# A change to a kernel

A Trainium2 kernel in raw Bass. Each change is traced through the code before it is run; then its result is given, and at the end why.

## The inputs

From the reference program:

~~~python
D_MODEL = 1024
BATCH = 1
SEQ = 512
DEPTH = 1
HEAD_DIM = 64
ATTN_HEADS = 8
ATTN_W = ATTN_HEADS * HEAD_DIM
CONV_W = 256
MEM_HEADS = 4
MEM_W = MEM_HEADS * HEAD_DIM
MIX_W = ATTN_W + CONV_W + MEM_W
N_MEM = 256
DILATED_PATTERNS = ((128, 1), (512, 4), (2048, 16))
ROPE_THETA = 500000.0
ROT_DIM = HEAD_DIM // 4
CONV_K = 31
FFN_CONV_K = 3
D_FF = 2816
IN_COLS = 3 * ATTN_W + 2 * CONV_W + MEM_W
SPLITS = (ATTN_W, 2 * ATTN_W, 3 * ATTN_W, 3 * ATTN_W + 2 * CONV_W)
NORM_EPS = 1e-6
NEG_INF = -1e30
DEPTH_2 = 2
FOX_HEADS = 8
NSA_HEADS = 8
NSA_KV_HEADS = 2
NSA_GROUP = NSA_HEADS // NSA_KV_HEADS
CMP_BLOCK = 32
CMP_STRIDE = 16
CMP_HIDDEN = 4 * HEAD_DIM
SEL_BLOCK = 64
SEL_TOPK = 16
WINDOW = 512
Q_BLOCK = 128
ROPE_DIM = HEAD_DIM // 4
D_FF_2 = 4 * D_MODEL
RMS_EPS = 1e-6
FORGET_BIAS_INIT = 3.0
FORCE_SCORE = 1e6
NEG_BIG = -1e30
FOX_W = FOX_HEADS * HEAD_DIM
NSA_W = NSA_HEADS * HEAD_DIM
KV_W = NSA_KV_HEADS * HEAD_DIM
D_IN = sum(SPLITS_2)
def setup_inputs(seed=0):
    out = dict(first_inputs(seed))
    for name, value in second_inputs(seed + 1).items():
        if name != "x":
            out[name + "_2"] = value
    return out
def setup_inputs(seed=0):
    import zlib
    import numpy as np
    out = dict(_drawn_inputs(seed))
    spreads = {}
    factors = {'mix_norm_g': 6.98,
     'mem_norm_g': 8.0,
     'q_norm_g': 8.0,
     'k_norm_g': 8.0,
     'mq_norm_g': 8.0,
     'mk_norm_g': 8.0,
     'conv_dw_b': 4.167,
     'conv_ln_g': 6.126,
     'conv_ln_b': 7.287,
     'ffn_norm_g': 3.717,
     'ffn_dw_b': 3.722,
     'norm_mix_2': 7.44,
     'b_forget_2': 5.378,
     'cmp_pos_2': 8.0,
     'cmp_b1_2': 8.0,
     'cmp_b2_2': 8.0,
     'norm_mlp_2': 3.831,
     'norm_final_2': 2.867}
    for name, (base, spread) in spreads.items():
        noise = np.random.default_rng([zlib.crc32(name.encode()), seed]).standard_normal(out[name].shape)
        drawn = base * np.exp(spread * noise) if base else spread * noise
        out[name] = __import__('jax').numpy.asarray(drawn.astype(out[name].dtype))
    for name, factor in factors.items():
        out[name] = (out[name] * factor).astype(out[name].dtype)
    return out
~~~

## The kernel

This version passes the check below. Parts that the changes do not touch are left out, as marked.

~~~python
import numpy as np
import concourse.bass as bass
from concourse import mybir
from contextlib import ExitStack
P = 128
S = 512
D = 1024
DC = D // P
HD = 64
NMEM = 256
CONV_K, CONV_W = 31, 256
HALO = CONV_K // 2
FF1, FF2 = 2816, 4096
LAYERS = 2
CMP_LEN, CMP_STEP = 32, 16
NCMP = (S - CMP_LEN) // CMP_STEP + 1
EPS = 1e-6
BIG = 1e30
TT = S // P
RING = 3
B_IN1, B_OUT1, B_UP1, B_DOWN1 = 0, 22, 30, 74
DOWN1_BLOCKS = 3
B_L = B_DOWN1 + DC * DOWN1_BLOCKS
IN1_ORDER = [("ga", 0), ("gg", 0), ("ga", 1), ("gg", 1), ("v", 0), ("q", 0), ("k", 0), ("v", 1), ("q", 1), ("k", 1),
             ("km", 0), ("q", 2), ("k", 2), ("km", 1), ("q", 3), ("k", 3), ("vm", 0), ("qm", 0), ("v", 2), ("qm", 1),
             ("vm", 1), ("v", 3)]
IN1_TAPS = {5: 5, 6: 3, 7: 3, 8: 6, 9: 3, 10: 3, 11: 5, 12: 3, 13: 3, 14: 5, 15: 3, 16: 3, 17: 6, 18: 5, 19: 6}
IN2, TURNS, GATES, BOTH, OUT2, UPDOWN = 0, 7, 31, 47, 55, 63
LAYER_BLOCKS = UPDOWN + 64
NBLOCKS = B_L + LAYERS * LAYER_BLOCKS
_PAR = [("mix_g", 8), ("mem_g", 8), ("q_g", 1), ("k_g", 1), ("mq_g", 1), ("mk_g", 1), ("inv_freq", 1),
# ... lines 32 to 41 left out
NPAR = _at
EARLY = PAR["ffn_g"][0]
def build(nc, xT, memT, positions, wstream, params, fconst, bconst, lncount, trig2, out):
    dt = mybir.dt
    f32, f32r, bf16 = dt.float32, dt.float32r, dt.bfloat16
    ALU, ACT, AX = mybir.AluOpType, mybir.ActivationFunctionType, mybir.AxisListType
    ctx = ExitStack()
    with ctx:
        KIB = 1024
        base = 16512
        def at(name, shape, dtype, offset):
            return nc.alloc_sbuf_tensor_at(name, [P, *shape], dtype, offset=base + offset)
        def sem(name):
            return ctx.enter_context(nc.semaphore(name))
# ... lines 56 to 61 left out
        R = 84 * KIB
        T = R + 88 * KIB
# ... lines 64 to 74 left out
        sqm = at("sqm", [2, NMEM], f32, R + 83 * KIB)
        accm = at("accm", [NMEM], f32, R + 85 * KIB)
        conv_acc = at("conv_acc", [2, S], f32, R + 47 * KIB)
        lnc = at("lnc", [TT, S], f32, R + 67 * KIB)
        srow = at("srow", [4, S], f32, R + 51 * KIB)
        vt1 = at("vt1", [2, S], f32, R + 75 * KIB)
        cos1 = at("cos1", [S], f32, R + 79 * KIB)
        sin1 = at("sin1", [S], f32, R + 81 * KIB)
        mem_x = at("mem_x", [DC, NMEM], f32, R)
        mn_hi = at("mn_hi", [DC, NMEM], f32r, R + 51 * KIB)
        mn_lo = at("mn_lo", [DC, NMEM], f32r, R + 59 * KIB)
        angle = at("angle", [3, 32], f32, R + 32 * KIB)
        pos_i = at("pos_i", [32], dt.int32, R + 33 * KIB)
        pos_f = at("pos_f", [32], f32, R + 34 * KIB)
        trig = at("trig", [2, 32], f32, R + 35 * KIB)
# ... lines 90 to 101 left out
        gates = at("gates", [TT, 24], f32, R + 50 * KIB + 512)
# ... lines 103 to 131 left out
        prow = at("prow", [4, S], f32, T)
# ... lines 133 to 135 left out
        Q = T + 16 * KIB
# ... lines 137 to 140 left out
        bc = at("bc", [2 * P + 4 * 248 + 8 * P], bf16, Q)
# ... lines 142 to 144 left out
        cols = at("cols", [4, 64], f32, Q + 32)
        cmpc = at("cmpc", [4, TT, 8], f32, Q + 32 + 1024)
# ... lines 147 to 155 left out
        def pcol(name, i=0, n=1):
            a = PAR[name][0] + i
            return par[:, a:a + n]
        ps = [ctx.enter_context(nc.psum_tensor(f"bank{i}", [P, S], f32)) for i in range(8)]
# ... lines 160 to 162 left out
        mem_loaded, par_loaded, mask_loaded, pos_loaded, lnc_loaded = (
            sem(n) for n in ("mem_loaded", "par_loaded", "mask_loaded", "pos_loaded", "lnc_loaded"))
        norm_sq, norm_sum, norm_rt, norm_hi, norm_lo = (
            sem(n) for n in ("norm_sq", "norm_sum", "norm_rt", "norm_hi", "norm_lo"))
        par_early, fc_loaded, norm_cols = sem("par_early"), sem("fc_loaded"), sem("norm_cols")
        norm_acc, norm_ri, norm_row = sem("norm_acc"), sem("norm_ri"), sem("norm_row")
# ... lines 169 to 176 left out
        trig_angle, trig_filled, trig_packed, trig_ready = (
            sem(n) for n in ("trig_angle", "trig_filled", "trig_packed", "trig_ready"))
        norm_gx = sem("norm_gx")
        scored, row_min, row_exp, p_scaled, p_turned, p_kept, pv_done = (
            sem(n) for n in ("scored", "row_min", "row_exp", "p_scaled", "p_turned", "p_kept",
                             "pv_done"))
        conv_taps, ln_sum, ln_centred, ln_sq, ln_rt, ln_full, ln_hi, ln_lo = (
            sem(n) for n in ("conv_taps", "ln_sum", "ln_centred", "ln_sq", "ln_rt", "ln_full", "ln_hi", "ln_lo"))
# ... lines 185 to 197 left out
        TAKER = {"q": "dve", "k": "dve", "qm": "act", "km": "act", "v": "act", "vm": "act", "ga": "dve",
# ... lines 199 to 201 left out
        def tile(kind, i, block, n, bank=None):
            who = TAKER[kind]
            taken[who] += 1
            tiles.append((kind, i, block, n, len(tiles) % 4 if bank is None else bank, who, taken[who]))
            return len(tiles) - 1
        IN1 = []
        for n, (kind, i) in enumerate(IN1_ORDER):
            IN1.append(tile(kind, i, B_IN1 + n, 1, n if n < 4 else (n - 4) % 3))
        QK = {t: e for e, t in enumerate(t for t in IN1 if tiles[t][0] in ("q", "k", "qm", "km"))}
        ROPE = {t: n for n, t in enumerate(t for t in IN1 if tiles[t][0] in ("q", "k"))}
        TURNED = {t: n for n, t in enumerate(t for t in IN1 if tiles[t][0] in ("v", "vm"))}
        def tokens(t):
            return NMEM if tiles[t][0] in ("km", "vm") else S
        OUT1 = [tile("add", m, B_OUT1 + m, 1) for m in range(DC)]
        UP1 = [tile(("fg", "fu")[i % 2], i // 2, B_UP1 + i, 1) for i in range(44)]
        DN1 = [tile("add", m, B_DOWN1 + DOWN1_BLOCKS * m, DOWN1_BLOCKS) for m in range(DC)]
# ... lines 218 to 220 left out
        V_SEQ = {4: 0, 5: 1, 0: 2, 1: 3, 2: 4, 3: 5}
        LIN = []
# ... lines 223 to 230 left out
            ph["gates"] = [tile("sig", n, o + GATES + n, 1, 3) for n in range(16)]
# ... lines 232 to 237 left out
                ph[f"down{half}"] = [tile("add", m, u + 16 + 2 * m, 2) for m in range(DC)]
            LIN.append(ph)
        def idx_of_rope(t):
            return tiles[t][1] + (4 if tiles[t][0] == "kr" else 0)
        def filled(t):
            return tiles[t][2] + tiles[t][3]
        def took(t):
            return (act_took if tiles[t][5] == "act" else dve_took), tiles[t][6]
        def first_sq(c):
            return sq[:, 0, :] if c == 0 else sq[:, 1, :] if c == DC - 1 else ps[6 + c % 2][:, :]
        NORM_AFTER = {2: OUT1, 3: DN1, 4: LIN[0]["out"], 5: LIN[0]["down1"], 6: LIN[1]["out"], 7: LIN[1]["down1"]}
        SCALED = {}
        for t in IN1[0:4] + UP1 + [t for ph in LIN for t in ph["in"] if tiles[t][0] in ("gate", "kz", "cmp", "v")]:
            SCALED[t] = len(SCALED) + 1
        NORM_G = {0: "mix_g", 1: "mem_g", 2: "ffn_g", 3: "norm_mix0", 4: "norm_mlp0", 5: "norm_mix1",
                  6: "norm_mlp1", 7: "norm_final"}
        T_ORDER = (0, 2, 1, 3)
        U1 = ([("b1", 2 * p + r, t) for p in range(4) for t in range(TT) for r in range(2)]
              + [("mem", 2 * p + r, t) for p in range(2) for t in range(TT) for r in range(2)])
        UF = [("fox", 2 * p + r, t) for p in range(4) for t in T_ORDER for r in range(2)]
        UN = [(k, p + 4 * r, t) for p in range(4) for t in T_ORDER for k in ("sel", "win") for r in range(2)]
        units, FIRST = list(U1), {"b1": 0}
# ... lines 260 to 264 left out
        NU = len(units)
        def width(u):
            kind, _, t = units[u][:3]
            return S if kind == "b1" else NMEM if kind == "mem" else P * (t + 1)
        LIN_OF = {FIRST["fox", l]: l for l in range(LAYERS)}
        GATED = ("sel", "win")
        def col_of(u):
            return (u + 16) % 64
        def s_bank(u):
            first = (2, 7, 0, 1) if units[u][3:] == (0,) else (0, 1, 2, 7)
            return ps[first[u % 4]]
        def output(u):
            kind, h, t = units[u][:3]
            cols_ = slice(t * P, (t + 1) * P)
            if kind in ("b1", "mem"):
                c = h // 2 + (6 if kind == "mem" else 0)
                return mix_hi[:, c, cols_], mix_lo[:, c, cols_]
            if kind == "fox":
                return ya_hi[:, h // 2, cols_], ya_lo[:, h // 2, cols_]
            return yn_hi[:, h % 4, cols_], yn_lo[:, h % 4, cols_]
        def outputs_before(u):
            return sum(1 for v in range(0, u, 2) if units[v][0] != "sel")
        RUNS = [(RING, B_L + TURNS), (B_L + TURNS + 24, B_L + LAYER_BLOCKS + TURNS),
# ... lines 288 to 290 left out
        def _(sp):
            sp.dma_start(w_raw[:, 0, :], wstream[0]).then_inc(w_loaded[0], 16)
            for n in range(4):
                sp.dma_start(x[:, 2 * n:2 * n + 2, :], xT[:, 2 * n:2 * n + 2, :]).then_inc(x_loaded[n], 16)
            for s in range(1, RING):
                sp.dma_start(w_raw[:, s, :], wstream[s]).then_inc(w_loaded[s], 16)
            sp.dma_start(mem_x[:, :, :], memT).then_inc(mem_loaded, 16)
            def load(slot, b, unsplit_before=False):
                if unsplit_before:
                    sp.wait_ge(blocks_done, b + (1 - RING))
                else:
                    sp.wait_ge(w_split, b + (1 - RING))
                sp.dma_start(w_raw[:, slot, :], wstream[b]).then_inc(w_loaded[slot], 16)
            for b0, b1 in RUNS:
                with sp.Fori(0, (b1 - b0) // RING) as turn:
                    for j in range(RING):
                        load((b0 + j) % RING, turn * RING + (b0 + j))
                for b in range(b0 + (b1 - b0) // RING * RING, b1):
# ... lines 309 to 315 left out
            def split(slot, loads, b, first=False):
                pool.wait_ge(w_loaded[slot], loads * 16)
                if not first:
                    pool.wait_ge(blocks_done, b + (1 - RING))
                nc.gpsimd.tensor_tensor(w_hi[:, slot, :], w_raw[:, slot, :], zeros,
                                        ALU.add).then_inc(w_rounded, 1)
                pool.wait_ge(w_rounded, b + 1)
                nc.gpsimd.tensor_tensor(w_lo[:, slot, :], w_raw[:, slot, :], w_hi[:, slot, :].bitcast(f32),
                                        ALU.subtract).then_inc(w_split, 1)
# ... lines 325 to 331 left out
            def split_run(b0, b1):
                with pool.Fori(0, (b1 - b0) // RING) as turn:
                    for j in range(RING):
                        split((b0 + j) % RING, turn + ((b0 + j) // RING + 1), turn * RING + (b0 + j))
                for b in range(b0 + (b1 - b0) // RING * RING, b1):
                    split(b % RING, b // RING + 1, b)
# ... lines 338 to 351 left out
        def _(pe):
# ... lines 353 to 404 left out
            def norm_spread(n, cols_=S):
                pe.wait_ge(norm_ri, max(n, 1))
                for t in range(cols_ // P):
                    col = ri[:, t:t + 1]
                    mm = nc.tensor.matmul(ps[7][:, t * P:(t + 1) * P], bass.AP(col.tensor, col.offset, [col.ap[0], [0, P]]),
                                          ident, start=True, stop=True)
                mm.then_inc(norm_row, 1)
            def norm(n):
                norm_mean(n)
                norm_spread(n)
            def linear_pair(ta, tb, ready, n=None):
                for c in range(DC):
                    linear(ta, hn_hi, hn_lo, S, DC, ready, part=(c, c + 1))
                    linear(tb, hn_hi, hn_lo, S, DC, part=(c, c + 1))
                    if n is not None and c == 3:
                        norm_mean(n)
                if n is not None:
                    norm_spread(n)
            def turn_tile(src, bank, n, rows=P):
                for t in range(n):
                    mm = nc.tensor.transpose(ps[bank][:, t * rows:(t + 1) * rows], src[0:rows, t * P:(t + 1) * P],
                                             ident[0:rows, 0:rows])
                return mm
            def rotate(n, src, cols_=S):
                if 0 < n <= len(ROPE):
                    pe.wait_ge(rope_sum, n)
                elif n:
                    pe.wait_ge(roped, n - len(ROPE))
                nc.tensor.matmul(ps[5][:, 0:cols_], rot, src, start=True, stop=True).then_inc(rotated, 1)
            def scores(i, u0, freed):
                kind, w = units[i][0], width(i)
                for u in (i, i + 1):
                    _, h, t = units[u][:3]
                    if u - u0 < 4:
                        pe.wait_ge(*freed[u - u0])
                    else:
                        pe.wait_ge(row_min if units[u - 4][0] == "b1" else row_exp, u - 3)
                    if kind == "fox":
                        nc.tensor.matmul(s_bank(u)[:, 0:w], headsel[0:96, h, :], c3[0:96, 0:w], start=True, stop=False)
# ... lines 444 to 459 left out
            def turn(j, u0):
                for u in (j, j + 1):
                    pe.wait_ge(p_scaled, u + 1)
                    if u - 2 >= u0:
                        pe.wait_ge(p_kept, u - 1)
                    for c in range(width(u) // P):
                        mm = nc.tensor.transpose(ps[4 + u % 2][:, c * P:(c + 1) * P],
                                                 prow[:, u % 4, c * P:(c + 1) * P], ident)
                    mm.then_inc(p_turned, 1)
# ... lines 469 to 496 left out
            def attend(u0, u1, freed, gates_from=None, gate_tiles=()):
                for i in range(u0, u1 + 6, 2):
                    gated_ = gates_from is not None and i >= gates_from
                    if gated_ and u0 <= i - 4 < u1:
                        turn(i - 4, u0)
                    if u0 < i < u1:
                        if units[i] == ("mem", 0, 0):
                            pe.wait_ge(qk_final, len(QK))
                        scores(i, u0, freed)
                    if not gated_ and u0 <= i - 4 < u1:
                        turn(i - 4, u0)
                    if i - 6 >= u0:
                        if i - 6 == gates_from:
                            pe.wait_ge(cmp_kept, 2 * (LIN_OF[u0] + 1))
                        values(i - 6)
                    if i < u1 and gated_:
                        for u in (i, i + 1):
                            t = units[u][2]
                            nc.tensor.matmul(s_bank(u)[:, t * P:width(u)], identb, causal, start=False,
                                             stop=True).then_inc(scored, 1)
                    for n in (i, i + 1):
                        if u0 == 0:
                            between1(n)
                        elif n < gates_from:
                            compressed(u0, n - u0)
                        elif n < u1:
                            c = 2 * (n - gates_from)
                            if c == 0:
                                pe.wait_ge(c_kept, TT * (LIN_OF[u0] + 1))
                            linear(gate_tiles[c // 8], hn_hi, hn_lo, S, DC, part=(c % 8, c % 8 + 2))
            def conv_mean():
                pe.wait_ge(conv_taps, 2 * CONV_K)
                for c in range(2):
                    mm = nc.tensor.matmul(ps[3][:, :], mean256, conv_acc[:, c, :], start=c == 0, stop=c == 1)
                mm.then_inc(ln_sum, 1)
            def conv_variance():
                pe.wait_ge(ln_sq, 2)
                for t in range(TT):
                    for c in range(2):
                        mm = nc.tensor.matmul(ps[3][:, t:t + 1], sqc[:, c, t * P:(t + 1) * P], mean256[:, 0:1],
                                              start=c == 0, stop=c == 1)
                mm.then_inc(ln_sum, 1)
            def between1(i):
                if i == 4:
                    pe.wait_ge(ln_ri, 1)
                    for t in range(TT):
                        col = lni[:, t:t + 1]
                        mm = nc.tensor.matmul(ps[3][:, t * P:(t + 1) * P],
                                              bass.AP(col.tensor, col.offset, [col.ap[0], [0, P]]), ident,
                                              start=True, stop=True)
                    mm.then_inc(ln_row, 1)
# ... lines 548 to 567 left out
            for i in range(len(IN1) + 2):
# ... lines 569 to 596 left out
                if 0 <= i - 1 < len(IN1):
# ... lines 598 to 610 left out
                    if t in TURNED:
                        pe.wait_ge(*took(t))
                        if TURNED[t]:
                            pe.wait_ge(v_kept, TURNED[t])
                        turn_tile(vt1[:, TURNED[t] % 2, :], 6, w // P).then_inc(v_turned, 1)
                if 0 <= i - 2 < len(IN1) and IN1[i - 2] in QK:
                    t = IN1[i - 2]
                    e = QK[t]
# ... lines 619 to 731 left out
        def _(act):
            A = nc.scalar.activation
            act.dma_start(par[:, 0:EARLY], params[:, 0:EARLY]).then_inc(par_early, 16)
            act.dma_start(fc[:, :], fconst).then_inc(fc_loaded, 16)
            def norm_first(n, src, hi):
                for c in range(DC):
                    if n == 0 and c % 2 == 0:
                        act.wait_ge(x_loaded[c // 2], 16)
                    if n == 0 and c == 0:
                        act.wait_ge(par_early, 16)
                    A(hi[:, c, :], src[:, c, :], ACT.Identity, scale=pcol(NORM_G[n], c)).then_inc(norm_hi, 1)
                    if n == 0 and c % 2 == 1:
                        if c > 1:
                            act.wait_ge(norm_lo, c - 1)
                        A(ps[5][:, :], src[:, c, :], ACT.Identity, scale=pcol(NORM_G[n], c)).then_inc(norm_gx, 1)
            def norm_first_squares(n, src):
                for c in range(DC):
                    if n == 0 and c >= 3:
                        act.wait_ge(norm_acc, c - 2)
                    elif n and c >= 2:
                        act.wait_ge(norm_acc, (DC - 2) * n + max(c - 2, 1))
                    A(first_sq(c) if n == 0 else sqm[:, c % 2, :], src[:, c, :], ACT.Square).then_inc(norm_sq, 1)
            def norm_first_root(n, cols_=S):
                act.wait_ge(norm_sum, n + 1)
                A(rt[:, 0:cols_ // P], ps[7][:, 0:cols_ // P], ACT.Sqrt, bias=pcol("eps")).then_inc(norm_rt, 1)
            def norm(n, src):
                for c in range(DC):
                    act.wait_ge(dve_took, tiles[NORM_AFTER[n][c]][6])
                    if c >= 2:
                        act.wait_ge(norm_acc, (DC - 2) * n + max(c - 2, 1))
                    else:
                        act.wait_ge(norm_sum, n)
                    A(sq[:, c % 2, :], src[:, c, :], ACT.Square).then_inc(norm_sq, 1)
                act.wait_ge(norm_sum, n + 1)
                A(rt[:, 0:TT], ps[7][:, 0:TT], ACT.Sqrt, bias=pcol("eps")).then_inc(norm_rt, 1)
            def norm_ahead(n, ts_):
                for c in range(DC):
                    act.wait_ge(dve_took, tiles[ts_[c]][6])
                    A(hn_hi[:, c, :], x[:, c, :], ACT.Identity, scale=pcol(NORM_G[n], c)).then_inc(norm_hi, 1)
                    if c >= 2:
                        act.wait_ge(norm_acc, (DC - 2) * n + max(c - 2, 1))
                    else:
                        act.wait_ge(norm_sum, n)
                    A(sq[:, c % 2, :], x[:, c, :], ACT.Square).then_inc(norm_sq, 1)
                act.wait_ge(norm_sum, n + 1)
                A(rt[:, 0:TT], ps[7][:, 0:TT], ACT.Sqrt, bias=pcol("eps")).then_inc(norm_rt, 1)
                act.wait_ge(norm_row, n)
                A(rs[:, :], ps[7][:, :], ACT.Copy).then_inc(rs_kept, 1)
            def exp_row(u):
                kind, w = units[u][0], width(u)
                act.wait_ge(row_min, u + 1)
                src = srow[:, u % 4, :] if kind == "b1" else s_bank(u)[:, 0:w]
                A(prow[:, u % 4, 0:w], src, ACT.Exp, scale=-1.0, bias=cols[:, 0, col_of(u):col_of(u) + 1],
                  accum_out=cols[:, 1, col_of(u):col_of(u) + 1]).then_inc(row_exp, 1)
            def keep_turned(u):
                act.wait_ge(p_turned, u + 1)
                A(pT[:, u % 4, 0:width(u)], ps[4 + u % 2][:, 0:width(u)], ACT.Copy).then_inc(p_kept, 1)
            def attend(u0, u1, gates_from=None, gate_tiles=()):
                for i in range(u0, u1 + 4, 2):
                    for n in (i, i + 1):
                        if gates_from is not None and n < gates_from:
                            compressed(u0, n - u0)
                        g = -1 if gates_from is None else (n - gates_from) // 4 - 1
                        if 0 <= g < len(gate_tiles) and (n - gates_from) % 4 == 0:
                            act.wait_ge(*took(gate_tiles[g]))
                            A(sg[:, g, :], sg[:, g, :], ACT.Tanh, scale=0.5).then_inc(gated, 1)
                    for r in range(2):
                        if i - 4 >= u0:
                            keep_turned(i - 4 + r)
                        if 0 < i < u1:
                            exp_row(i + r)
            def compressed(u0, n):
                t, step = n // 8, n % 8
                done = TT * LIN_OF[u0] + t
                if step == 3:
                    act.wait_ge(c_shift, done + 1)
                    if t:
                        act.wait_ge(c_turned, done)
                    A(cprob[:, :, 0:NCMP], crow[:, 0:8 * NCMP].rearrange("p (h n) -> p h n", h=8), ACT.Exp,
                      scale=-1.0).then_inc(c_exp, 1)
                if step == 5:
                    act.wait_ge(c_turned, done + 1)
                    A(cprobT[:, t, :], ps[3][:, 0:256], ACT.Copy).then_inc(c_kept, 1)
            norm_first(0, x, hn_hi)
            act.dma_start(pos_i[:, :], positions).then_inc(pos_loaded, 16)
            act.dma_start(par[:, EARLY:], params[:, EARLY:]).then_inc(par_loaded, 16)
            norm_first_squares(0, x)
            act.wait_ge(mem_loaded, 16)
            norm_first(1, mem_x, mn_hi)
            norm_first_root(0)
            act.wait_ge(norm_row, 1)
            A(rs[:, :], ps[7][:, :], ACT.Copy).then_inc(rs_kept, 1)
            act.dma_start(lnc[:, :, :], lncount).then_inc(lnc_loaded, 16)
            act.dma_start(bc[:, :], bconst).then_inc(mask_loaded, 16)
            for i in range(len(IN1) + 1):
                if i == len(IN1) - 1:
                    for c in range(2):
                        act.wait_ge(ln_centred, c + 1)
                        A(sqc[:, c, :], conv_acc[:, c, :], ACT.Square).then_inc(ln_sq, 1)
                    act.wait_ge(ln_sum, 2)
                    A(lnr[:, :], ps[3][:, 0:TT], ACT.Sqrt, bias=pcol("eps")).then_inc(ln_rt, 1)
                if i == len(IN1):
                    for u in range(2):
                        exp_row(u)
                if i == 2:
                    norm_first_squares(1, mem_x)
                    act.wait_ge(trig_angle, 1)
                    A(trig[:, :, :], angle[:, 0:2, :], ACT.Sin).then_inc(trig_packed, 1)
                    act.wait_ge(trig_packed, 1)
                    act.wait_ge(trig_filled, 2)
                    for n, full in enumerate((sin1, cos1)):
                        for row in (0, 8, 64, 72):
                            act.dma_start(full[row:row + 8, :].rearrange("f (a j) -> f a j", a=16),
                                          trig[:, n, :]).then_inc(trig_ready, 16)
                if i == 6:
                    norm_first_root(1, NMEM)
                if i < len(IN1):
# ... lines 849 to 1004 left out
        def _(dve):
            V = nc.vector
            chain = [0]
            def link(ins):
                chain[0] += 1
                ins.then_inc(dve_chain, 1)
                dve.wait_ge(dve_chain, chain[0])
            def norm_add(n, c, cols_=S):
                dve.wait_ge(norm_sq, DC * n + c + 1)
                if c > 1:
                    dve.wait_ge(norm_acc, (DC - 2) * n + c - 1)
                run, q_ = (accm, sqm) if n == 1 else (acc, sq)
                V.tensor_tensor(run[:, 0:cols_], q_[:, 0, 0:cols_] if c == 1 else run[:, 0:cols_],
                                first_sq(c) if n == 0 else q_[:, c % 2, 0:cols_], ALU.add).then_inc(norm_acc, 1)
            def norm_inverse(n, cols_=S):
                dve.wait_ge(norm_rt, n + 1)
                V.reciprocal(ri[:, 0:cols_ // P], rt[:, 0:cols_ // P]).then_inc(norm_ri, 1)
            def scale(t):
                dve.wait_ge(blocks_done, filled(t))
                bank = ps[tiles[t][4]]
                V.tensor_tensor(bank[:, :], bank[:, :], rs[:, :], ALU.mult).then_inc(rs_applied, 1)
            def norm(n, src):
                norm_inverse(n)
                dve.wait_ge(norm_row, n)
                for c in range(DC):
                    V.scalar_tensor_tensor(out=yout[:, c, :], in0=src[:, c, :], scalar=pcol(NORM_G[n], c), in1=ps[7][:, :],
                                           op0=ALU.mult, op1=ALU.mult).then_inc(out_full, 1)
            def norm_low(n, src, hi, lo):
                for c in range(DC):
                    dve.wait_ge(norm_hi, DC * n + c + 1)
                    V.scalar_tensor_tensor(out=lo[:, c, :], in0=src[:, c, :], scalar=pcol(NORM_G[n], c),
                                           in1=hi[:, c, :].bitcast(f32), op0=ALU.mult, op1=ALU.subtract).then_inc(norm_lo, 1)
            def norm_columns(n, cols_=S):
                a, b = (0, TT) if n == 0 else (TT, TT + cols_ // P)
                dve.wait_ge(norm_rt, n + 1)
                V.tensor_scalar(cols[:, 3, a:b], ps[7][:, 0:b - a], EPS, EPS, ALU.add, ALU.mult)
                V.reciprocal(cols[:, 2, a:b], rt[:, 0:b - a]).then_inc(norm_cols, 1)
            taps = [0]
            def conv_tap():
# ... lines 1044 to 1061 left out
            def between1(i):
                if i == 6:
                    dve.wait_ge(ln_row, 1)
                    for c in range(2):
                        V.scalar_tensor_tensor(out=lny[:, c, :], in0=conv_acc[:, c, :], scalar=pcol("ln_g", c),
                                               in1=ps[3][:, :], op0=ALU.mult, op1=ALU.mult).then_inc(ln_full, 1)
            def compressed(u0, n):
# ... lines 1069 to 1078 left out
                if step == 3:
# ... lines 1080 to 1082 left out
                    if t == 0:
                        vb = bass.AP(valid0.tensor, valid0.offset, [valid0.ap[0], [0, 8], [1, NCMP]])
                        link(V.tensor_tensor(pr, pr, vb, ALU.mult))
                    link(V.reciprocal(cmpc[:, 2, t, :], cmpc[:, 1, t, :]))
                    link(V.tensor_tensor(cmpc[:, 3, t, :], cmpc[:, 2, t, :], gates[:, t, 0:22:3], ALU.mult))
                    w_ = cmpc[:, 3, t, :]
                    wb = bass.AP(w_.tensor, w_.offset, [w_.ap[0], [1, 8], [0, NCMP]])
                    V.tensor_tensor(pr, pr, wb, ALU.mult).then_inc(c_prob, 1)
            def minima(i):
                for u in (i, i + 1):
                    kind, h, t = units[u][:3]
                    w, mn = width(u), cols[:, 0, col_of(u):col_of(u) + 1]
                    dve.wait_ge(scored, u + 1)
                    if kind == "b1":
                        V.tensor_tensor_reduce(out=srow[:, u % 4, :], in0=s_bank(u)[:, :], in1=lnc[:, t, :], scale=1.0,
                                               scalar=3e38, op0=ALU.add, op1=ALU.min, accum_out=mn).then_inc(row_min, 1)
                    else:
                        V.tensor_reduce(mn, s_bank(u)[:, 0:w], AX.X, ALU.min).then_inc(row_min, 1)
            def scale_rows(j):
                kind, h, t = units[j][:3]
                k = col_of(j)
                r, f = cols[:, 2, k:k + 2], cols[:, 3, k:k + 2]
                dve.wait_ge(row_exp, j + 2)
                link(V.reciprocal(r, cols[:, 1, k:k + 2]))
                if kind in GATED:
                    a_ = 3 * h + (1 if kind == "sel" else 2)
                    link(V.tensor_tensor(f, r, gates[:, t, a_:a_ + 13:12], ALU.mult))
                    r = f
                for u in (j, j + 1):
                    V.tensor_scalar(prow[:, u % 4, 0:width(u)], prow[:, u % 4, 0:width(u)], r[:, u - j:u - j + 1], None,
                                    ALU.mult).then_inc(p_scaled, 1)
            def attend(u0, u1, gates_from=None, gate_tiles=()):
                for i in range(u0, u1 + 6, 2):
                    gated_ = gates_from is not None and i >= gates_from
                    g = (i - gates_from) // 4 - 1 if gated_ else -1
                    if 0 <= g < len(gate_tiles) and (i - gates_from) % 4 == 0:
                        if g == 0:
                            dve.wait_ge(scored, gates_from)
                        if g == 12:
                            dve.wait_ge(pv_done, outputs_before(gates_from))
                        dve.wait_ge(blocks_done, filled(gate_tiles[g]))
                        V.tensor_tensor(sg[:, g, :], ps[3][:, :], rs[:, :], ALU.mult).then_inc(dve_took, 1)
                    if gated_ and u0 <= i - 2 < u1:
                        scale_rows(i - 2)
                    if u0 < i < u1:
                        minima(i)
                    if not gated_ and u0 <= i - 2 < u1:
                        scale_rows(i - 2)
                    for n in (i, i + 1):
                        if u0 == 0:
                            between1(n)
                        elif n < gates_from:
                            compressed(u0, n - u0)
                    j = i - 6
                    if j >= u0 and units[j][0] != "sel":
                        dve.wait_ge(pv_done, outputs_before(j) + 1)
                        hi, lo = output(j)
                        V.tensor_copy(hi, ps[6][:, 0:P]).then_inc(o_hi, 1)
                        dve.wait_ge(o_hi, outputs_before(j) + 1)
                        V.tensor_tensor(lo, ps[6][:, 0:P], hi.bitcast(f32), ALU.subtract).then_inc(o_lo, 1)
# ... lines 1143 to 1174 left out
            TWO_PI = 2 * np.pi
# ... lines 1176 to 1178 left out
            MAGIC = 12582912.0
            PI = 3.1415925
            ang, turns, red = (angle[:, i, :] for i in range(3))
            link(V.tensor_copy(pos_f[:, :], pos_i[:, :]))
            link(V.tensor_scalar(ang, pos_f[:, :], pcol("inv_freq"), None, ALU.mult))
            link(V.tensor_scalar(turns, ang, 1.0 / TWO_PI, MAGIC, ALU.mult, ALU.add))
            link(V.tensor_scalar(turns, turns, -MAGIC, None, ALU.add))
            for c_ in (C1, C2, C3):
                link(V.scalar_tensor_tensor(out=ang, in0=turns, scalar=-c_, in1=ang, op0=ALU.mult, op1=ALU.add))
            norm_columns(0)
            norm_inverse(0)
            link(V.tensor_scalar(turns, ang, np.pi / 2, None, ALU.add))
            link(V.tensor_scalar(red, turns, PI, -TWO_PI, ALU.is_gt, ALU.mult))
            link(V.tensor_tensor(turns, turns, red, ALU.add))
            link(V.tensor_scalar(turns, turns, PI, -PI, ALU.min, ALU.max))
            V.tensor_scalar(ang, ang, PI, -PI, ALU.min, ALU.max).then_inc(trig_angle, 1)
            V.memset(conv_in[:, :, 0:HALO], 0.0)
            V.memset(conv_in[:, :, HALO + S:], 0.0)
            dve.wait_ge(mem_loaded, 16)
            norm_low(1, mem_x, mn_hi, mn_lo)
            dve.wait_ge(rs_kept, 1)
            for i in range(len(IN1) + 2):
                if i == 2:
                    for c in range(1, DC - 1):
                        norm_add(1, c, NMEM)
                if i == 6:
                    dve.wait_ge(trig_ready, 128)
                if i == 6:
                    norm_columns(1, NMEM)
                if i == 20:
                    dve.wait_ge(ln_sum, 1)
                    for c in range(2):
                        V.tensor_tensor(conv_acc[:, c, :], conv_acc[:, c, :], ps[3][:, :], ALU.subtract).then_inc(ln_centred, 1)
                if i == 22:
                    dve.wait_ge(ln_rt, 1)
                    V.reciprocal(lni[:, :], lnr[:, :]).then_inc(ln_ri, 1)
                    minima(0)
                if i < len(IN1) and tiles[IN1[i]][0] == "gg":
                    c = tiles[IN1[i]][1]
                    scale(IN1[i - 1])
                    scale(IN1[i])
                    dve.wait_ge(*took(IN1[i]))
                    dve.wait_ge(rs_applied, SCALED[IN1[i]])
                    V.tensor_tensor(conv_in[:, c, HALO:HALO + S], ps[tiles[IN1[i - 1]][4]][:, :], tmp[:, 2, :],
                                    ALU.mult).then_inc(dve_took, 1)
# ... lines 1224 to 1308 left out
            for l in range(LAYERS):
# ... lines 1310 to 1320 left out
                for i in range(len(jobs) + 2):
# ... lines 1322 to 1351 left out
                    if i == 3:
# ... lines 1353 to 1358 left out
                        V.scalar_tensor_tensor(out=za[:, :, 0:8], in0=z[:, :, 0:8], scalar=-1.0, in1=z[:, :, 0:8],
                                               op0=ALU.mult, op1=ALU.max).then_inc(fg_abs, 1)
                        link(V.tensor_scalar(mz, z[:, :, 0:8], 0.0, None, ALU.min))
                        dve.wait_ge(fg_exp, l + 1)
                        link(V.tensor_scalar(gates[:, :, :], ze[:, :, 8:32], 1.0, None, ALU.add))
                        link(V.reciprocal(gates[:, :, :], gates[:, :, :]))
                        e8 = ze[:, :, 0:8]
                        link(V.tensor_scalar(w_, e8, 2.0, None, ALU.add))
                        link(V.reciprocal(w_, w_))
# ... lines 1368 to 1452 left out
def _blocks(w, chunks=8):
    k, m = w.shape
    kc_, mt_ = k // P, m // P
    w = w.reshape(kc_, P, mt_, P).transpose(2, 1, 0, 3)
    pad = -kc_ % 8
    if pad:
        w = np.concatenate([w, np.zeros((mt_, P, pad, P), w.dtype)], axis=2)
    return w.reshape(mt_, P, (kc_ + pad) // 8, 1024).transpose(0, 2, 1, 3).reshape(-1, P, 1024)
# ... lines 1461 to 1466 left out
    for kind, n in IN1_ORDER:
# ... lines 1468 to 1498 left out
    def put(name, a):
        at, w = PAR[name]
        par[:a.shape[0], at:at + w] = a
    def chunks(v):
        return v.reshape(-1, P).T
# ... lines 1504 to 1534 left out
def _inv_freq():
    f = np.float32
    return np.power(f(500000.0), -np.arange(0, 16, 2, dtype=f) / f(16)).astype(f)
# ... lines 1538 to 1556 left out
    sel = np.zeros((P, 8, P), f)
# ... lines 1558 to 1560 left out
    bconst = np.concatenate([np.eye(P, dtype=f), causal, cmask, sel.reshape(P, -1)], axis=1).astype(np.dtype("bfloat16"))
# ... lines 1562 to 1564 left out
    lnc = np.where(count > 0, -np.log(np.maximum(count, 1)), BIG).astype(f)
    lnc = lnc.reshape(TT, P, S).transpose(1, 0, 2)
# ... lines 1567 to 1572 left out
def kernel(**inputs):
# ... lines 1574 to 1576 left out
    fconst, bconst, lnc, trig2 = _constants()
    arrays = {
        "xT": np.ascontiguousarray(i["x"][0].T.reshape(DC, P, S).transpose(1, 0, 2)),
        "memT": np.ascontiguousarray(i["mem"][0].T.reshape(DC, P, NMEM).transpose(1, 0, 2)),
        "positions": np.tile(i["positions"].reshape(16, 32), (8, 1)),
# ... lines 1582 to 1585 left out
    aps = [nc.dram_tensor(n, a.shape, mybir.dt.from_np(a.dtype), kind="ExternalInput").ap() for n, a in arrays.items()]
    out = nc.dram_tensor("out", (P, DC, S), mybir.dt.float32, kind="ExternalOutput").ap()
# ... lines 1588 to 1591 left out
~~~

## The check

Each version is built for the chip and then run in the instruction-level simulator with its race detector on. The run must end, and the outputs must be finite and agree with the reference within bounds. A version can fail by a data race, a semaphore race, a deadlock, NaN or inf, wrong values, a read of memory that it has not written, or a refusal by the build. The simulator fills memory that was never written with NaN and refuses most reads of bytes that still belong to an earlier tile. The race detector takes semaphore waits and drains, with what follows from them, as order. Queue order serves between TensorE's matmuls and transposes, except in the row-tile case below; on another engine it does not order a compute instruction's write after an earlier compute instruction's read, whatever the distance. It also counts as data races, when nothing orders them, two engines on one PSUM bank and 32-partition quadrant, reads included; two matmuls from different row tiles of one tiling mode into one bank and quadrant; and two Pool instructions in which different Q7 cores both read or both write the same 16 partitions, the cores being counted from each operand's start partition. A wait on an engine's compute instruction covers its earlier compute instructions. Most reads of SBUF or PSUM bytes last written under another tensor's name are refused, padding included.

## Change 1, to the kernel above

~~~diff
--- before.py
+++ after.py
@@ -18,13 +18,14 @@
 BIG = 1e30
 TT = S // P
 RING = 3
+SINES_AT = 7
 B_IN1, B_OUT1, B_UP1, B_DOWN1 = 0, 22, 30, 74
 DOWN1_BLOCKS = 3
 B_L = B_DOWN1 + DC * DOWN1_BLOCKS
 IN1_ORDER = [("ga", 0), ("gg", 0), ("ga", 1), ("gg", 1), ("v", 0), ("q", 0), ("k", 0), ("v", 1), ("q", 1), ("k", 1),
              ("km", 0), ("q", 2), ("k", 2), ("km", 1), ("q", 3), ("k", 3), ("vm", 0), ("qm", 0), ("v", 2), ("qm", 1),
              ("vm", 1), ("v", 3)]
-IN1_TAPS = {5: 5, 6: 3, 7: 3, 8: 6, 9: 3, 10: 3, 11: 5, 12: 3, 13: 3, 14: 5, 15: 3, 16: 3, 17: 6, 18: 5, 19: 6}
+IN1_TAPS = {3: 3, 4: 4, 5: 5, 6: 3, 7: 3, 8: 6, 9: 3, 10: 3, 11: 6, 12: 3, 13: 3, 14: 6, 15: 3, 16: 3, 17: 5, 18: 3}
 IN2, TURNS, GATES, BOTH, OUT2, UPDOWN = 0, 7, 31, 47, 55, 63
 LAYER_BLOCKS = UPDOWN + 64
 NBLOCKS = B_L + LAYERS * LAYER_BLOCKS
@@ -177,8 +178,8 @@
         trig_angle, trig_filled, trig_packed, trig_ready = (
             sem(n) for n in ("trig_angle", "trig_filled", "trig_packed", "trig_ready"))
         norm_gx = sem("norm_gx")
-        scored, row_min, row_exp, p_scaled, p_turned, p_kept, pv_done = (
-            sem(n) for n in ("scored", "row_min", "row_exp", "p_scaled", "p_turned", "p_kept",
+        scored, row_min, row_exp, row_sum, p_scaled, p_turned, p_kept, pv_done = (
+            sem(n) for n in ("scored", "row_min", "row_exp", "row_sum", "p_scaled", "p_turned", "p_kept",
                              "pv_done"))
         conv_taps, ln_sum, ln_centred, ln_sq, ln_rt, ln_full, ln_hi, ln_lo = (
             sem(n) for n in ("conv_taps", "ln_sum", "ln_centred", "ln_sq", "ln_rt", "ln_full", "ln_hi", "ln_lo"))
@@ -245,6 +246,8 @@
             return (act_took if tiles[t][5] == "act" else dve_took), tiles[t][6]
         def first_sq(c):
             return sq[:, 0, :] if c == 0 else sq[:, 1, :] if c == DC - 1 else ps[6 + c % 2][:, :]
+        def mem_sq(c):
+            return sqm[:, c % 2, :] if c in (0, DC - 1) else ps[(6, 4)[c % 2]][:, 0:NMEM]
         NORM_AFTER = {2: OUT1, 3: DN1, 4: LIN[0]["out"], 5: LIN[0]["down1"], 6: LIN[1]["out"], 7: LIN[1]["down1"]}
         SCALED = {}
         for t in IN1[0:4] + UP1 + [t for ph in LIN for t in ph["in"] if tiles[t][0] in ("gate", "kz", "cmp", "v")]:
@@ -273,6 +276,10 @@
         def s_bank(u):
             first = (2, 7, 0, 1) if units[u][3:] == (0,) else (0, 1, 2, 7)
             return ps[first[u % 4]]
+        def in_place(u):
+            return units[u][0] in GATED
+        def exponentials(u):
+            return s_bank(u)[:, 0:width(u)] if in_place(u) else prow[:, u % 4, 0:width(u)]
         def output(u):
             kind, h, t = units[u][:3]
             cols_ = slice(t * P, (t + 1) * P)
@@ -301,7 +308,16 @@
                 else:
                     sp.wait_ge(w_split, b + (1 - RING))
                 sp.dma_start(w_raw[:, slot, :], wstream[b]).then_inc(w_loaded[slot], 16)
+            for b in range(RING, SINES_AT):
+                load(b % RING, b)
+            sp.wait_ge(trig_packed, 1)
+            sp.wait_ge(trig_filled, 2)
+            for n, full in enumerate((sin1, cos1)):
+                for row in (0, 8, 64, 72):
+                    sp.dma_start(full[row:row + 8, :].rearrange("f (a j) -> f a j", a=16),
+                                 trig[:, n, :]).then_inc(trig_ready, 16)
             for b0, b1 in RUNS:
+                b0 = max(b0, SINES_AT)
                 with sp.Fori(0, (b1 - b0) // RING) as turn:
                     for j in range(RING):
                         load((b0 + j) % RING, turn * RING + (b0 + j))
@@ -437,6 +453,8 @@
                     _, h, t = units[u][:3]
                     if u - u0 < 4:
                         pe.wait_ge(*freed[u - u0])
+                    elif in_place(u - 4):
+                        pe.wait_ge(p_scaled, u - 3)
                     else:
                         pe.wait_ge(row_min if units[u - 4][0] == "b1" else row_exp, u - 3)
                     if kind == "fox":
@@ -612,6 +630,8 @@
                         pe.wait_ge(*took(t))
                         if TURNED[t]:
                             pe.wait_ge(v_kept, TURNED[t])
+                        else:
+                            pe.wait_ge(norm_acc, 2 * (DC - 2))
                         turn_tile(vt1[:, TURNED[t] % 2, :], 6, w // P).then_inc(v_turned, 1)
                 if 0 <= i - 2 < len(IN1) and IN1[i - 2] in QK:
                     t = IN1[i - 2]
@@ -750,7 +770,7 @@
                         act.wait_ge(norm_acc, c - 2)
                     elif n and c >= 2:
                         act.wait_ge(norm_acc, (DC - 2) * n + max(c - 2, 1))
-                    A(first_sq(c) if n == 0 else sqm[:, c % 2, :], src[:, c, :], ACT.Square).then_inc(norm_sq, 1)
+                    A(first_sq(c) if n == 0 else mem_sq(c), src[:, c, :], ACT.Square).then_inc(norm_sq, 1)
             def norm_first_root(n, cols_=S):
                 act.wait_ge(norm_sum, n + 1)
                 A(rt[:, 0:cols_ // P], ps[7][:, 0:cols_ // P], ACT.Sqrt, bias=pcol("eps")).then_inc(norm_rt, 1)
@@ -781,8 +801,16 @@
                 kind, w = units[u][0], width(u)
                 act.wait_ge(row_min, u + 1)
                 src = srow[:, u % 4, :] if kind == "b1" else s_bank(u)[:, 0:w]
-                A(prow[:, u % 4, 0:w], src, ACT.Exp, scale=-1.0, bias=cols[:, 0, col_of(u):col_of(u) + 1],
-                  accum_out=cols[:, 1, col_of(u):col_of(u) + 1]).then_inc(row_exp, 1)
+                k = col_of(u)
+                ins = A(exponentials(u), src, ACT.Exp, scale=-1.0, bias=cols[:, 0, k:k + 1], accum_out=cols[:, 1, k:k + 1])
+                if kind not in GATED:
+                    ins.then_inc(row_exp, 1)
+                else:
+                    ins.then_inc(row_sum, 1)
+                    act.wait_ge(row_sum, sum(1 for v in units[:u + 1] if v[0] in GATED))
+                    _, h, t = units[u][:3]
+                    a_ = 3 * h + (1 if kind == "sel" else 2)
+                    A(cols[:, 3, k:k + 1], cols[:, 1, k:k + 1], ACT.Copy, scale=gates[:, t, a_:a_ + 1]).then_inc(row_exp, 1)
             def keep_turned(u):
                 act.wait_ge(p_turned, u + 1)
                 A(pT[:, u % 4, 0:width(u)], ps[4 + u % 2][:, 0:width(u)], ACT.Copy).then_inc(p_kept, 1)
@@ -821,8 +849,8 @@
             norm_first_root(0)
             act.wait_ge(norm_row, 1)
             A(rs[:, :], ps[7][:, :], ACT.Copy).then_inc(rs_kept, 1)
-            act.dma_start(lnc[:, :, :], lncount).then_inc(lnc_loaded, 16)
-            act.dma_start(bc[:, :], bconst).then_inc(mask_loaded, 16)
+            act.wait_ge(trig_angle, 1)
+            A(trig[:, :, :], angle[:, 0:2, :], ACT.Sin).then_inc(trig_packed, 1)
             for i in range(len(IN1) + 1):
                 if i == len(IN1) - 1:
                     for c in range(2):
@@ -830,19 +858,14 @@
                         A(sqc[:, c, :], conv_acc[:, c, :], ACT.Square).then_inc(ln_sq, 1)
                     act.wait_ge(ln_sum, 2)
                     A(lnr[:, :], ps[3][:, 0:TT], ACT.Sqrt, bias=pcol("eps")).then_inc(ln_rt, 1)
+                    exp_row(0)
                 if i == len(IN1):
-                    for u in range(2):
-                        exp_row(u)
-                if i == 2:
+                    exp_row(1)
+                if i == 4:
                     norm_first_squares(1, mem_x)
-                    act.wait_ge(trig_angle, 1)
-                    A(trig[:, :, :], angle[:, 0:2, :], ACT.Sin).then_inc(trig_packed, 1)
-                    act.wait_ge(trig_packed, 1)
-                    act.wait_ge(trig_filled, 2)
-                    for n, full in enumerate((sin1, cos1)):
-                        for row in (0, 8, 64, 72):
-                            act.dma_start(full[row:row + 8, :].rearrange("f (a j) -> f a j", a=16),
-                                          trig[:, n, :]).then_inc(trig_ready, 16)
+                if i == 8:
+                    act.dma_start(lnc[:, :, :], lncount).then_inc(lnc_loaded, 16)
+                    act.dma_start(bc[:, :], bconst).then_inc(mask_loaded, 16)
                 if i == 6:
                     norm_first_root(1, NMEM)
                 if i < len(IN1):
@@ -1015,7 +1038,8 @@
                     dve.wait_ge(norm_acc, (DC - 2) * n + c - 1)
                 run, q_ = (accm, sqm) if n == 1 else (acc, sq)
                 V.tensor_tensor(run[:, 0:cols_], q_[:, 0, 0:cols_] if c == 1 else run[:, 0:cols_],
-                                first_sq(c) if n == 0 else q_[:, c % 2, 0:cols_], ALU.add).then_inc(norm_acc, 1)
+                                first_sq(c) if n == 0 else mem_sq(c) if n == 1 else q_[:, c % 2, 0:cols_],
+                                ALU.add).then_inc(norm_acc, 1)
             def norm_inverse(n, cols_=S):
                 dve.wait_ge(norm_rt, n + 1)
                 V.reciprocal(ri[:, 0:cols_ // P], rt[:, 0:cols_ // P]).then_inc(norm_ri, 1)
@@ -1029,8 +1053,8 @@
                 for c in range(DC):
                     V.scalar_tensor_tensor(out=yout[:, c, :], in0=src[:, c, :], scalar=pcol(NORM_G[n], c), in1=ps[7][:, :],
                                            op0=ALU.mult, op1=ALU.mult).then_inc(out_full, 1)
-            def norm_low(n, src, hi, lo):
-                for c in range(DC):
+            def norm_low(n, src, hi, lo, chunks):
+                for c in chunks:
                     dve.wait_ge(norm_hi, DC * n + c + 1)
                     V.scalar_tensor_tensor(out=lo[:, c, :], in0=src[:, c, :], scalar=pcol(NORM_G[n], c),
                                            in1=hi[:, c, :].bitcast(f32), op0=ALU.mult, op1=ALU.subtract).then_inc(norm_lo, 1)
@@ -1083,8 +1107,8 @@
                     if t == 0:
                         vb = bass.AP(valid0.tensor, valid0.offset, [valid0.ap[0], [0, 8], [1, NCMP]])
                         link(V.tensor_tensor(pr, pr, vb, ALU.mult))
-                    link(V.reciprocal(cmpc[:, 2, t, :], cmpc[:, 1, t, :]))
-                    link(V.tensor_tensor(cmpc[:, 3, t, :], cmpc[:, 2, t, :], gates[:, t, 0:22:3], ALU.mult))
+                    link(V.tensor_tensor(cmpc[:, 2, t, :], cmpc[:, 1, t, :], gates[:, t, 0:22:3], ALU.mult))
+                    link(V.reciprocal(cmpc[:, 3, t, :], cmpc[:, 2, t, :]))
                     w_ = cmpc[:, 3, t, :]
                     wb = bass.AP(w_.tensor, w_.offset, [w_.ap[0], [1, 8], [0, NCMP]])
                     V.tensor_tensor(pr, pr, wb, ALU.mult).then_inc(c_prob, 1)
@@ -1101,15 +1125,11 @@
             def scale_rows(j):
                 kind, h, t = units[j][:3]
                 k = col_of(j)
-                r, f = cols[:, 2, k:k + 2], cols[:, 3, k:k + 2]
+                r, total = cols[:, 2, k:k + 2], cols[:, 3 if kind in GATED else 1, k:k + 2]
                 dve.wait_ge(row_exp, j + 2)
-                link(V.reciprocal(r, cols[:, 1, k:k + 2]))
-                if kind in GATED:
-                    a_ = 3 * h + (1 if kind == "sel" else 2)
-                    link(V.tensor_tensor(f, r, gates[:, t, a_:a_ + 13:12], ALU.mult))
-                    r = f
+                link(V.reciprocal(r, total))
                 for u in (j, j + 1):
-                    V.tensor_scalar(prow[:, u % 4, 0:width(u)], prow[:, u % 4, 0:width(u)], r[:, u - j:u - j + 1], None,
+                    V.tensor_scalar(prow[:, u % 4, 0:width(u)], exponentials(u), r[:, u - j:u - j + 1], None,
                                     ALU.mult).then_inc(p_scaled, 1)
             def attend(u0, u1, gates_from=None, gate_tiles=()):
                 for i in range(u0, u1 + 6, 2):
@@ -1183,10 +1203,10 @@
             link(V.tensor_scalar(ang, pos_f[:, :], pcol("inv_freq"), None, ALU.mult))
             link(V.tensor_scalar(turns, ang, 1.0 / TWO_PI, MAGIC, ALU.mult, ALU.add))
             link(V.tensor_scalar(turns, turns, -MAGIC, None, ALU.add))
+            norm_columns(0)
+            norm_inverse(0)
             for c_ in (C1, C2, C3):
                 link(V.scalar_tensor_tensor(out=ang, in0=turns, scalar=-c_, in1=ang, op0=ALU.mult, op1=ALU.add))
-            norm_columns(0)
-            norm_inverse(0)
             link(V.tensor_scalar(turns, ang, np.pi / 2, None, ALU.add))
             link(V.tensor_scalar(red, turns, PI, -TWO_PI, ALU.is_gt, ALU.mult))
             link(V.tensor_tensor(turns, turns, red, ALU.add))
@@ -1194,11 +1214,9 @@
             V.tensor_scalar(ang, ang, PI, -PI, ALU.min, ALU.max).then_inc(trig_angle, 1)
             V.memset(conv_in[:, :, 0:HALO], 0.0)
             V.memset(conv_in[:, :, HALO + S:], 0.0)
-            dve.wait_ge(mem_loaded, 16)
-            norm_low(1, mem_x, mn_hi, mn_lo)
             dve.wait_ge(rs_kept, 1)
             for i in range(len(IN1) + 2):
-                if i == 2:
+                if i == 4:
                     for c in range(1, DC - 1):
                         norm_add(1, c, NMEM)
                 if i == 6:
@@ -1209,14 +1227,17 @@
                     dve.wait_ge(ln_sum, 1)
                     for c in range(2):
                         V.tensor_tensor(conv_acc[:, c, :], conv_acc[:, c, :], ps[3][:, :], ALU.subtract).then_inc(ln_centred, 1)
+                if i == 21:
+                    minima(0)
                 if i == 22:
                     dve.wait_ge(ln_rt, 1)
                     V.reciprocal(lni[:, :], lnr[:, :]).then_inc(ln_ri, 1)
-                    minima(0)
                 if i < len(IN1) and tiles[IN1[i]][0] == "gg":
                     c = tiles[IN1[i]][1]
                     scale(IN1[i - 1])
                     scale(IN1[i])
+                    dve.wait_ge(mem_loaded, 16)
+                    norm_low(1, mem_x, mn_hi, mn_lo, range(4 * c, 4 * c + 4))
                     dve.wait_ge(*took(IN1[i]))
                     dve.wait_ge(rs_applied, SCALED[IN1[i]])
                     V.tensor_tensor(conv_in[:, c, HALO:HALO + S], ps[tiles[IN1[i - 1]][4]][:, :], tmp[:, 2, :],
@@ -1361,7 +1382,6 @@
                         link(V.tensor_scalar(mz, z[:, :, 0:8], 0.0, None, ALU.min))
                         dve.wait_ge(fg_exp, l + 1)
                         link(V.tensor_scalar(gates[:, :, :], ze[:, :, 8:32], 1.0, None, ALU.add))
-                        link(V.reciprocal(gates[:, :, :], gates[:, :, :]))
                         e8 = ze[:, :, 0:8]
                         link(V.tensor_scalar(w_, e8, 2.0, None, ALU.add))
                         link(V.reciprocal(w_, w_))
~~~

### Trace

1. Hunks in order.
- `SINES_AT = 7`, and a new `IN1_TAPS` that starts at i=3.
- A new semaphore `row_sum`.
- `mem_sq(c)`: memory squares in `sqm`, ps[6] and ps[4].
- `in_place` and `exponentials`: sel/win exponentials stay in the score bank (0, 1, 2 or 7).
- SP: blocks 3..6 loaded first, then eight sine DMAs, then runs from 7.
- PE: `p_scaled` wait in `scores`; `norm_acc` wait before the first turn into ps[6].
- ACT: squares through `mem_sq`; the gated row sum multiplied into `cols[:,3]`; Sin before the loop; squares at i=4; `lnc`/`bc` DMAs at i=8; `exp_row(0)` at i=21.
- DVE: `norm_add`, `norm_low` with chunks, reciprocals in `compressed` and `scale_rows`, `norm_columns(0)` moved, `minima(0)` at i=21, and no reciprocal of `gates`.

2. Tap count. Old: 5+3+3+6+3+3+5+3+3+5+3+3+6+5+6 = 62. New: 3+4+5+3+3+6+3+3+6+3+3+6+3+3+5+3 = 62, and PE waits for `2 * CONV_K` = 62. Taps end at i=18, before the `ln_sum` wait at i=20. Are the inputs ready at i=3? `conv_in[:,0]` is written at i=1 and `conv_in[:,1]` at i=3. The body of `conv_tap`, its waits and its tap order are left out, so this stays open.

3. SP runs. The first run was (3, 105), since B_L = 74+24 = 98. Now b0=7: 98//3 = 32 trips cover 7..102, and the tail covers 103, 104. Slots are b%3, first 7%3=1. Blocks 3..6 use slots 0,1,2,0. Every block is loaded once, so Pool's `w_loaded` counts hold. The other runs start above 7.

4. Can SP hang at `trig_packed`? It needs ACT past `norm_row` 1 and `trig_angle` 1. DVE reaches `trig_angle` after `norm_rt` 1, which ACT issues earlier; `norm_ri` is issued on the way and lets PE spread. Blocks 0..6 are already requested: `load(6)` needs `w_split` 4, and block 3's split needs `blocks_done` 1. Nothing printed in this chain needs block 7. The filler of `trig_filled` is not shown. Eight DMAs give 128, matching DVE's wait at i=6. SP waits on ACT's Sin before reading `trig`; the removed ACT self-wait went with its DMAs.

5. Moved range reduction. `norm_columns(0)` and `norm_inverse(0)` now precede the C1..C3 loop. The preceding `turns` write is linked, and each loop step is linked. ACT's root needs nothing from the angle, so no cycle appears.

6. Memory squares. c=0 uses sqm[0]; c=1,3,5 use ps[4]; c=2,4,6 use ps[6]; c=7 uses sqm[1]. ACT's c=3 waits `norm_acc` 6+1=7, the add of c=1, so ps[4] is free. c=4 waits 8, the add of c=2, freeing ps[6]. c=6 waits 10, the add of c=4. c=7 waits 11. DVE reads `mem_sq(c)` after `norm_sq` 8+c+1, with one PSUM input and `accm` or `sqm` from SBUF. ACT and DVE therefore do not meet in one bank.

7. Who else touches ps[6] and ps[4] then? Tile 4 (`v`,0) turns into ps[6]; `TURNED` is 0, and the new `else` waits `norm_acc` 12, the add of c=6. That also puts PE's later uses of ps[4] behind c=5. Does the wait cycle? ACT does the squares at i=4 before taking tile 4, DVE adds at i=4, and both need only tiles 0..3. `norm_mean(1)` is called in unseen lines; its trip cannot be checked.

8. `norm_low`. c=0 does chunks 0..3 and c=1 does 4..7: eight increments as before, ahead of tile 10 (`km`). It waits `mem_loaded` and `norm_hi`, both produced before ACT's loop. The new argument is required; the only printed caller passes it.

9. In-place exponentials. ACT waits `row_min` u+1, reads the bank and writes f32 back, legal for PSUM. DVE waits `row_exp` j+2, then reads it into `prow`. PE reuses the bank for u only after `p_scaled` u-3, the count for unit u-4. In gated trips, DVE scales i-4 at trip i-2, before PE's trip-i scores need it. No cycle shows. After the attention, PE's final `turn` has waited for every `p_scaled`, which covers reuse of banks 0..2 and 7.

10. `prow` hazard. Formerly ACT wrote slot u%4 after `keep_turned(u-4)`. Does DVE now overwrite it while PE still transposes? ACT runs `keep_turned(u-4)`, which waits `p_turned` u-3, before `exp_row(u)`. DVE waits `row_exp` j+2. The order carries through that chain, also at the fox-to-gated change.

11. `row_sum` and `cols`. The k-th gated unit increments once, and ACT waits for exactly that count, cumulative over layers. This wait is needed: the Trainium skill's Vector page reports a ScalarE accumulator output read stale as the next op's `scale` when nothing intervenes. Here the accumulator is the input, and the wait closes the same hazard. `gates` is written by DVE before the `row_min` that ACT waits on. The scale is a [P,1] operand, a form the ScalarE page describes.

12. Algebra. `gates` now holds 1+e. Formerly (1/sum)(1/(1+e)); now 1/(sum(1+e)). Column `3h+1` or `3h+2` for h and h+4 equals the old stride of 12. `compressed` makes the same change with `0:22:3`, eight heads. No printed reader still wants the sigmoid.

13. The early `minima(0)`. ACT at i=21 runs `exp_row(0)` before taking tile 21; DVE at i=21 waits `scored` 2. The first scores use banks 0 and 1, last held by tiles 19 ((19-4)%3=0) and 20 (1), both taken by ACT before i=21. Tile 21 uses bank 2. If PE scored only after turning tile 21, a cycle would form; that order is left out. `scored` follows earlier PE work, which covers `srow` over `mn_hi` if tile 20's matmuls precede it.

14. `lnc` and `bc` move to ACT i=8, far before i=21. The wait for `lnc_loaded` is in unseen lines, so its place relative to `minima(0)` stays open. Bytes R+67..75 KiB meet no printed tensor.

15. Weighing. No printed line yields a failure. The riskiest new access is DVE's read of the score bank after ACT's in-place write, closed by `row_exp` j+2 and PE's `p_scaled` u-3. The residual risk is a hang or race around the unseen placement of first scores, memory mean, taps and `lnc_loaded`. The forecast is a pass.

Verdict before the run: it passes the check (chance of passing: 70 in 100).

### Result

The version passed the check. It also gave the right result on a Trainium2 chip.

## Why change 1 passed

A near version failed with a data race:

~~~text
PsumBankConflict: PSUM bank conflict (core 0): DVE READ(bank6) and the earlier Activation WRITE(bank6) both use PSUM bank 6, partitions 0-31, and nothing orders them: the earlier instruction is Activation instruction #41 and engine DVE is only synchronized with Activation instructions through #40.
Prior Instruction I-13073 : ACT Activation wait:S[norm_acc]>=7 out=[dt.float32@bank6_set+256:[[512, 128], [1, 256]]] in=[dt.float32@mem_x_74_set+768:[[2048, 128], [1, 256]], 0, 1, 0] func=ActivationFunctionType.Square  update:S[norm_sq]++1
[cut]
~~~

From that version to this one (the hunks that bear on the fault; 5 others are left out):

~~~diff
--- before.py
+++ after.py
@@ -248,5 +248,5 @@
             return sq[:, 0, :] if c == 0 else sq[:, 1, :] if c == DC - 1 else ps[6 + c % 2][:, :]
         def mem_sq(c):
-            return sqm[:, c % 2, :] if c in (0, DC - 1) else ps[6][:, (c % 2) * NMEM:(c % 2 + 1) * NMEM]
+            return sqm[:, c % 2, :] if c in (0, DC - 1) else ps[(6, 4)[c % 2]][:, 0:NMEM]
         NORM_AFTER = {2: OUT1, 3: DN1, 4: LIN[0]["out"], 5: LIN[0]["down1"], 6: LIN[1]["out"], 7: LIN[1]["down1"]}
         SCALED = {}
~~~

The easiest place to break is the pipelined memory squares. ACT may run one square ahead: for c=3 it waits only `norm_acc` 7, the add of c=1, so DVE may still be adding c=2.

In the near version `mem_sq` gave `ps[6][:, (c % 2) * NMEM:(c % 2 + 1) * NMEM]`. The columns were disjoint, but c=2 and c=3 shared bank 6. The message names ACT's write at `bank6_set+256` from `mem_x_74_set+768`, which is c=3 (3 × 256), with `wait:S[norm_acc]>=7`. The DVE read is likely the add of c=2, since it waits `norm_sq` 11 while the square of c=3 brings 12; this fits the message's synchronization through #40 against #41.

Here `ps[(6, 4)[c % 2]][:, 0:NMEM]` puts neighbouring chunks in different banks. A bank returns two chunks later: c=3 waits 7, c=4 waits 8, c=5 waits 9 and c=6 waits 10, each the add of c-2. PE's `pe.wait_ge(norm_acc, 2 * (DC - 2))`, 12, keeps the first turn into bank 6 behind the last add that reads it, c=6.

The rule is in the check's text and the message: two engines on one PSUM bank and quadrant need order. The Trainium skill's PSUM page says the same collision is a hardware error even at disjoint columns.

The trace in hindsight. The forecast was right. Step 6 decided it, with step 7 for PE: the chunk-to-bank map and the waits 7, 8, 10 and 11 recount correctly; it left out c=5, which waits 9. Step 15 ranked the in-place score bank as riskiest, while the near run broke in the memory squares, which step 6 had closed. Steps 2, 4, 7, 13 and 14 left doubts on unprinted lines: `conv_tap`'s inputs, the filler of `trig_filled`, `norm_mean(1)`, the place of the first scores, and the `lnc_loaded` wait. The pass settles these for the check; the run on the chip gave the right result, though that alone does not prove each order.

To carry over. When a double-buffered scratch moves from SBUF to PSUM and the producer may run one chunk ahead of another engine, check that the two buffers lie in different banks, since disjoint columns of one bank and quadrant still conflict.
